# A change to a kernel

A Trainium2 kernel in raw Bass. Each change is traced through the code before it is run; then its result is given, and at the end why.

## The inputs

From the reference program:

~~~python
D_MODEL = 1024
BATCH = 1
SEQ = 512
DEPTH = 2
DEC_BATCH = 8
DEC_SEQ = 16
PAST_LEN = 256
CHUNK = 64
Q_BLOCK = 128
N_EVEN = (DEPTH + 1) // 2
N_ODD = DEPTH // 2
ALPHA = (2 * DEPTH) ** 0.25
BETA = (8 * DEPTH) ** -0.25
EPS = 1e-5
NEG_INF = -1e30
MLA_HEADS = 8
Q_LORA = 256
KV_LORA = 128
MLA_NOPE_DIM = 64
MLA_ROPE_DIM = 32
MLA_QK_DIM = MLA_NOPE_DIM + MLA_ROPE_DIM
MLA_V_DIM = 64
MLA_ROPE_THETA = 10000.0
MLA_W = MLA_HEADS * MLA_V_DIM
DIFF_HEADS = 4
DIFF_HD = 64
DIFF_ROT = DIFF_HD // 4
ROPE_THETA = 500000.0
DIFF_W = DIFF_HEADS * 2 * DIFF_HD
SB_HEADS = 16
SB_HD = 64
SB_W = SB_HEADS * SB_HD
EVEN_SECTIONS = (Q_LORA, KV_LORA, MLA_ROPE_DIM, MLA_W, DIFF_W, DIFF_W, DIFF_W, DIFF_W)
EVEN_IN = Q_LORA + KV_LORA + MLA_ROPE_DIM + MLA_W + 4 * DIFF_W
EVEN_OUT = MLA_W + DIFF_W
DV_START = Q_LORA + KV_LORA + MLA_ROPE_DIM + MLA_W + 2 * DIFF_W
kernel_name = 'hybrid_stream_mla_diff_stickbreak_step'
~~~

The reference program's inputs, by name, type and shape:

~~~text
x_prompt: float32 [1, 512, 1024]
x_sample: float32 [8, 16, 1024]
cache_mla_ckv: float32 [1, 8, 256, 128]
cache_mla_krope: float32 [1, 8, 256, 32]
cache_diff_k: float32 [1, 8, 256, 4, 2, 64]
cache_diff_v: float32 [1, 8, 256, 4, 128]
cache_sb_k: float32 [1, 8, 256, 16, 64]
cache_sb_v: float32 [1, 8, 256, 16, 64]
w_in_even: float32 [1, 1024, 2976]
q_norm_g: float32 [1, 256]
w_uq: float32 [1, 256, 768]
kv_norm_g: float32 [1, 128]
w_uk: float32 [1, 128, 8, 64]
w_uv: float32 [1, 128, 8, 64]
diff_lambda_q: float32 [1, 2, 64]
diff_lambda_k: float32 [1, 2, 64]
diff_subln_g: float32 [1, 128]
w_out_even: float32 [1, 1024, 1024]
ln_even_g: float32 [1, 1024]
ln_even_b: float32 [1, 1024]
w_in_odd: float32 [1, 1024, 4096]
w_out_odd: float32 [1, 1024, 1024]
ln_odd_g: float32 [1, 1024]
ln_odd_b: float32 [1, 1024]
~~~

## The kernel

This version passes the check below. Parts that the changes do not touch are left out, as marked.

~~~python
from contextlib import ExitStack
import math
import numpy as np
import concourse.bass as bass
from concourse import mybir
F32 = mybir.dt.float32
BF16 = mybir.dt.bfloat16
ALU = mybir.AluOpType
ACT = mybir.ActivationFunctionType
AX_X = mybir.AxisListType.X
P = 128
D = 1024
KD = D // P
SEQ, STREAMS, NEW, PAST = 512, 8, 16, 256
PT_TILES = SEQ // P
TILES = PT_TILES + 1
S_TILE = PT_TILES
TOK = TILES * P
CKV_SLOTS = 2
STAGES = 3
F32R = mybir.dt.float32r
MASKS = 2 * P + NEW
SMALL = 13
ALPHA = 4 ** 0.25
EPS = 1e-5
MH, NOPE, ROT, MV = 8, 64, 32, 64
QK = NOPE + ROT
QL, KVL = 256, 128
SEC_A = QL + KVL + ROT
DH, HD, DROT = 4, 64, 16
MLA_W = MH * MV
DIFF_W = DH * 2 * HD
LAM_INIT = 0.8 - 0.6 * math.exp(-0.3 * 0)
MLA_SCALE = QK ** -0.5
HEAD_SCALE = HD ** -0.5
GROUPS, GH = 4, 4
GW = GH * HD
DIFF_ROWS = DH * 2 * NEW
QUAD = 2 * NEW
def pipeline(steps, fillers, place, after=None, ahead=None):
    jobs, done, later = [], 0, {}
    turns = len(steps) + 3
    def between(i, here):
        nonlocal done
        if place != here:
            return []
        want = len(fillers) * (i + 1) // turns
        out = [job for bundle in fillers[done:want] for job in bundle]
        done = want
        return later.pop(i, []) + out if place == "end" else out + later.pop(i, [])
    for job in (ahead(steps[0]) if ahead else []):
        jobs.append(job)
    for i in range(turns):
        if i < len(steps):
            jobs.append(("score", steps[i]))
            if steps[i][0] == "D":
                jobs.append(("score2", steps[i]))
            if ahead and i + 1 < len(steps):
                jobs += ahead(steps[i + 1])
        if 1 <= i <= len(steps):
            jobs.append(("weigh", steps[i - 1]))
        jobs += between(i, "turn")
        if 2 <= i < len(steps) + 2:
            jobs.append(("turn", steps[i - 2]))
            if steps[i - 2][0] == "B":
                jobs.append(("turn2", steps[i - 2]))
        jobs += between(i, "value")
        if 3 <= i:
            jobs.append(("value", steps[i - 3]))
            for turns_on, job in (after(steps[i - 3]) if after else []):
                later.setdefault(i + turns_on, []).append(job)
        if i < len(steps) and steps[i][0] in ("B", "BS"):
            jobs.append(("stick", steps[i]))
        jobs += between(i, "end")
    for i in sorted(later):
        jobs += later[i]
    return jobs
def mingle(prompt, samples):
    n = len(prompt) // len(samples)
    return [s for i, one in enumerate(samples) for s in prompt[i * n:(i + 1) * n] + [one]]
HALF = 256
QUARTERS = 4
SECTIONS = [name + i for name in ("A", "G", "dk", "dv", "dq", "gd", "out00", "out01") for i in "01"]
for _g in range(GROUPS):
    SECTIONS += [f"k{_g}", f"v{_g}", f"q{_g}", f"g{_g}"]
SECTIONS += ["out100", "out101", "out110", "out111"]
def convert(*sections):
    return [("cvt", QUARTERS * SECTIONS.index(s) + k) for s in sections for k in range(QUARTERS)]
def beside(bundles, conversions):
    n = len(bundles)
    return [b + conversions[len(conversions) * i // n:len(conversions) * (i + 1) // n] for i, b in enumerate(bundles)]
def flat_jobs(bundles):
    return [job for bundle in bundles for job in bundle]
COMPLETE = (0, 1, 2)
def out_blocks(job):
    _, layer, part, t, _ = job
    if part == 0:
        return range(0, 4)
    if layer == 0 or t in COMPLETE:
        return range(4, 8)
    return range(4, 6) if part == 1 else range(6, 8)
def last_part(layer, t):
    return 1 if layer == 0 or t in COMPLETE else 2
def make_schedule():
    tiles = range(TILES)
    jobs = [("xT", 0, t, h) for t in tiles for h in range(2)] + convert("A0", "A1")
    jobs += [("A", t, 0) for t in tiles]
    jobs += flat_jobs(beside([[("A", t, 1)] for t in tiles], convert("G0"))) + convert("G1") + [("rms",)]
    jobs += [("G", t, 0) for t in tiles]
    jobs += flat_jobs(beside([[("G", t, 1)] for t in tiles], convert("dk0")))
    jobs += [("latT", t) for t in tiles] + [("lam",)]
# ... lines 112 to 119 left out
    fill = [[("clear",), ("dk", 0)]]
# ... lines 121 to 123 left out
    fill += beside([[("dv", t, 0)] for t in tiles], convert("dv1"))
    fill += beside([[("dv", t, 1)] for t in tiles], convert("dq0"))
    fill += [convert("dq1")[:2], convert("dq1")[2:], [("dq", S_TILE)], [("dq", 0)]]
    steps = mingle([("M", t, h) for t in range(PT_TILES) for h in range(MH)], [("MS", b) for b in range(STREAMS)])
    jobs += pipeline(steps, fill, "end", ahead=lambda s: [("cacheT",) + s] if s[0] == "MS" else [])
    jobs += [("dqT", S_TILE), ("dqT", 0), ("om",), ("qblocks",)]
    fill = []
# ... lines 131 to 134 left out
    steps = mingle([("D", t, h) for t in range(PT_TILES) for h in range(DH)], [("DS", b) for b in range(STREAMS)])
    jobs += pipeline(
        steps, fill, "end",
        ahead=lambda s: [("cacheT",) + s + (k,) for k in range(2)] if s[0] == "DS" else [],
        after=lambda s: [(1, ("dsT", s[1]))] if s[0] == "DS" else [(1, ("post", s[1]))] if s[2] == DH - 1 else [])
    jobs += [("gd", S_TILE), ("gate", 3), ("od",)]
    jobs += flat_jobs(beside([[("ogT", t, 0)] for t in tiles], convert("out000")))
# ... lines 142 to 155 left out
    jobs += [("shift", 0, S_TILE)]
    def project(g):
        if g:
            keys = [[("k", g, 0)]] + [[("k", g, t), ("kT", g, t - 1)] for t in tiles[1:]]
        else:
            keys = [[("k", g, 0), ("xT", 1, 2, 0), ("xT", 1, 2, 1)], [("k", g, 1), ("kT", g, 0), ("xT", 1, 3, 0), ("xT", 1, 3, 1)],
                    [("k", g, 2), ("kT", g, 1)], [("k", g, 3), ("kT", g, 2)]]
        fill = beside(keys, convert(f"v{g}"))
        values = [[("v", g, t)] for t in tiles]
        if g:
            values[0] += [("kT", g, S_TILE)]
            fill += beside(values, convert(f"q{g}"))
        else:
            fill += values[:2] + [[("kT", g, 3), ("xT", 1, S_TILE, 0), ("xT", 1, S_TILE, 1), ("k", g, S_TILE)]]
            values[2] += [("kT", g, S_TILE)]
            fill += beside(values[2:], convert(f"q{g}"))
        fill += beside([[("q", g, blk, part)] for blk in range(2) for part in range(2)], convert(f"g{g}"))
        gates = [[("g", g, 0, 0)], [("g", g, 0, 1), ("sig", g, 0)], [("g", g, 1, 0), ("silu", g, 0)], [("g", g, 1, 1), ("sig", g, 1)]]
        return fill + beside(gates, convert(f"k{g + 1}" if g + 1 < GROUPS else "out100")) + [[("silu", g, 1)]]
    jobs += flat_jobs(project(0))
    for g in range(GROUPS):
        jobs += [("gblocks", g)]
        steps = mingle([("B", g, t, blk) for t in range(PT_TILES) for blk in range(2)],
                       [("BS", g, p) for p in range(STREAMS // 2)])
        if g + 1 < GROUPS:
            fill = project(g + 1)
        else:
            fill = [[("ocvt", 0), ("ocvt", 1)], [("ocvt", 2), ("ocvt", 3)]]
            fill += beside([[("out", 1, 0, t, 0)] for t in tiles], convert("out101"))
            fill += beside([[("out", 1, 0, t, 1)] for t in tiles], convert("out110") + [("ocvt", 4), ("ocvt", 5)])
            fill += beside([[("out", 1, 1, t, 0)] for t in (0, 1)], convert("out111"))
            fill += [[("out", 1, 1, 0, 1), ("ln", 1, 0)], [("shift", 1, 0), ("out", 1, 1, 1, 1), ("ln", 1, 1)]]
            fill += [[("shift", 1, 1), ("out", 1, 1, 2, 0)], [("out", 1, 1, 2, 1), ("ln", 1, 2)]]
            fill += [[("shift", 1, 2), ("out", 1, 1, 3, 0), ("out", 1, 1, 3, 1)], [("out", 1, 1, S_TILE, 0), ("out", 1, 1, S_TILE, 1)]]
        jobs += pipeline(
            steps, fill, "value",
            ahead=lambda s: [("cacheT",) + s + (k,) for k in range(2)] if s[0] == "BS" else [],
            after=lambda s: [(1, ("bsT", s[1], s[2]))] if s[0] == "BS"
            else [(1, ("otile", s[2]))] if s[1] == GROUPS - 1 and s[3] == 1 else [])
    jobs += [("otile", S_TILE)]
    for t in (3, S_TILE):
        jobs += [("out", 1, 2, t, 0), ("out", 1, 2, t, 1), ("ln", 1, t)]
    jobs += [("shift", 1, 3), ("shift", 1, S_TILE)]
    return jobs
SLOTS = {"pair0": (0, 1), "pair1": (2, 3), "turn0": (4,), "turn1": (5,), "value0": (6,), "proj0": (7,),
         "score0": (0,), "score1": (1,), "turn2": (2,), "proj1": (3,)}
PLAIN = {"proj": ("proj0", "proj1"), "score": ("score0", "score1"), "turn": ("turn0", "turn1", "turn2"), "value": ("value0",)}
PAIRED = {"proj": ("proj0",), "score": ("pair0", "pair1"), "turn": ("turn0", "turn1"), "value": ("value0",)}
RING_OF = {}
for _k in ("A", "G", "uq", "kn", "vm", "qa", "dq", "dk", "dv", "gd", "om", "out", "k", "v", "q", "g"):
    RING_OF[_k] = "proj"
for _k in ("xT", "latT", "qT", "wukT", "dqT", "dkT", "cacheT", "turn", "turn2", "ogT", "od", "kT", "dsT", "bsT"):
    RING_OF[_k] = "turn"
for _k in ("score", "score2"):
    RING_OF[_k] = "score"
RING_OF["value"] = "value"
def sections_of(job):
    kind = job[0]
    if kind in ("A", "G", "dv"):
        return [f"{kind}{job[2]}"]
    if kind in ("dk", "dq", "gd"):
        return [kind + "0", kind + "1"]
    if kind in ("k", "v", "q", "g"):
        return [f"{kind}{job[1]}"]
    if kind == "out":
        return [f"out{job[1]}{min(job[2], 1)}{job[4]}"]
    return []
def assign_banks(schedule):
    pairs = [i for i, j in enumerate(schedule) if j[0] in ("score", "value") and j[1][0] in ("B", "BS")]
    uses, turns, holder, where = {s: 0 for s in SLOTS}, {}, {}, {}
    for i, job in enumerate(schedule):
        ring = RING_OF.get(job[0])
        if ring:
            slots = (PAIRED if pairs[0] <= i <= pairs[-1] else PLAIN)[ring]
            n = turns.get(slots, 0)
            turns[slots] = n + 1
            slot = slots[n % len(slots)]
            uses[slot] += 1
            before = sorted({holder[b] for b in SLOTS[slot] if b in holder})
            where[job] = (slot, uses[slot], before)
            for b in SLOTS[slot]:
                holder[b] = (slot, uses[slot])
    return where
def turn_blocks(step):
    if step[0] in ("M", "D"):
        return [(j * P, P) for j in range(step[1] + 1)]
    if step[0] == "B":
        return [(j * P, P) for j in range(step[2] + 1)]
    return [(0, P), (P, P), (PAST, NEW)]
def width(step):
    a, n = turn_blocks(step)[-1]
    return a + n
def trunk_kernel(nc, a, out):
    schedule = make_schedule()
    where = assign_banks(schedule)
    steps = [j[1] for j in schedule if j[0] == "score"]
# ... lines 252 to 255 left out
    def sem(name):
        return ctx.enter_context(nc.semaphore(name))
    def alloc(stack, name, shape, dt=F32):
        return stack.enter_context(nc.sbuf_tensor(name, [P] + shape, dt))
    with ctx:
        def sb(name, shape, dt=F32):
            return alloc(ctx, name, shape, dt)
# ... lines 263 to 272 left out
        latT = work8[:, :, :].rearrange("p a b -> p (a b)")[:, 0:3 * TOK].rearrange("p (a b) -> p a b", a=3)
# ... lines 274 to 289 left out
        dv = alloc(l0, "dv", [TILES, DIFF_W])
        dkT = alloc(l0, "dkT", [DH, TOK])
        mlaK = alloc(l0, "mlaK", [MH, SEQ])
        vm = alloc(l0, "vm", [PT_TILES, MLA_W])
        uq = alloc(l0, "uq", [2, MH * QK])
# ... lines 295 to 314 left out
        qT = x_sb[:, :, :].rearrange("p a b -> p (a b)").rearrange("p (h n) -> p h n", h=MH)
# ... lines 316 to 319 left out
        qa = flat(work8)[:, 0:1024].rearrange("p (b n) -> p b n", b=STREAMS)
        wukT = flat(probs)[:, 512:1536].rearrange("p (h n) -> p h n", h=MH)
# ... lines 322 to 324 left out
        dqT = flat(x_sb)[:, 0:DH * TOK].rearrange("p (h n) -> p h n", h=DH)
# ... lines 326 to 338 left out
        kT = alloc(l1, "kT", [2, 2, TOK])
# ... lines 340 to 346 left out
        k_cT = alloc(l1, "k_cT", [2, 2, PAST])
# ... lines 348 to 352 left out
        pair = [ctx.enter_context(nc.psum_tensor(f"pair{i}", [P, 2, 512], F32)) for i in range(2)]
        bank = {b: ctx.enter_context(nc.psum_tensor(b, [P, 512], F32)) for b in ("turn0", "turn1", "value0", "proj0")}
# ... lines 355 to 390 left out
        def ps(job):
            return bank[where[job][0]]
        def score_view(job):
            s = job[1]
            return ps(job)[:, :, 0:width(s)] if s[0] == "B" else ps(job)[:, 0, 0:width(s)]
        def stick_view(s):
            p = probs1[:, nth[s] % 3, :, 0:width(s)]
            return p if s[0] == "B" else p[:, 0, :]
        def wait_filled(eng, job):
            eng.wait_ge(filled[where[job][0]], where[job][1])
        def wait_drained(eng, job):
            eng.wait_ge(drained[where[job][0]], where[job][1])
        def wait_bank(eng, job):
            for b, n in where[job][2]:
                eng.wait_ge(drained[b], n)
        def tok(t):
            return slice(t * P, (t + 1) * P)
        def new(b):
            return slice(SEQ + b * NEW, SEQ + (b + 1) * NEW)
        def ordinal(kinds, pick=lambda j: True):
            js = [j for j in schedule if j[0] in kinds and pick(j)]
            return {j: i + 1 for i, j in enumerate(js)}
# ... lines 413 to 417 left out
        ocvt_no = ordinal(("ocvt", "otile"))
        kn_no = ordinal(("k",))
        blocks_no = ordinal(("qblocks", "gblocks"))
        oval_no = ordinal(("value",), lambda j: j[1][0] in ("DS", "BS"))
        oval_jobs = list(oval_no)
        oval_turns = {j[1]: ("dsT", j[1][1]) if j[1][0] == "DS" else ("bsT",) + j[1][1:] for j in oval_jobs}
        exp_no = {s: i + 1 for i, s in enumerate(
            j for j in schedule if j[0] in ("score", "score2") and j[1][0] in ("M", "MS", "D", "DS"))}
        weigh_no = {s: i + 1 for i, s in enumerate(s for s in exp_steps if s[0] != "M")}
        units = {}
        for j in schedule:
            for sec in sections_of(j):
                units.setdefault(sec, [j, j])[1] = j
        stick_no = {s: i + 1 for i, s in enumerate(sb_steps)}
        w0 = a["w_in_even"].rearrange("a k c -> (a k) c")
        w1 = a["w_in_odd"].rearrange("a k c -> (a k) c")
        wo = [a["w_out_even"].rearrange("a k c -> (a k) c"), a["w_out_odd"].rearrange("a k c -> (a k) c")]
        x_p = a["x_prompt"].rearrange("b (t p) d -> p (b t) d", p=P)
        x_s = a["x_sample"].rearrange("b q d -> (b q) d")
        ckv_cache = a["cache_mla_ckv"].rearrange("a b (h p) c -> p (a b) h c", p=P)
        kr_cache = a["cache_mla_krope"].rearrange("a b (h p) c -> p (a b h) c", p=P)
        dk_cache = a["cache_diff_k"].rearrange("a b (h p) n i d -> p (a b) h (n i d)", p=P)
        dv_cache = a["cache_diff_v"].rearrange("a b (h p) n d -> p (a b) h (n d)", p=P)
        sk_cache = a["cache_sb_k"].rearrange("a b (h p) n d -> p (a b) h (n d)", p=P)
        sv_cache = a["cache_sb_v"].rearrange("a b (h p) n d -> p (a b) h (n d)", p=P)
        y_p = out[0].rearrange("b (t p) d -> t p (b d)", p=P)
        y_s = out[1].rearrange("b q d -> (b q) d")
# ... lines 445 to 458 left out
        def _(sp):
            C_Q, C_G = SEC_A + MLA_W, SEC_A
# ... lines 461 to 498 left out
            def load_diff_k(b):
                sp.dma_start(dk_c[:, b % 2, :, :], dk_cache[:, b, :, :]).then_inc(dk_in[b % 2], 16)
            def load_diff_v(b):
                sp.dma_start(dv_c[:, b % 2, :, :], dv_cache[:, b, :, :]).then_inc(dv_in[b % 2], 16)
            def load_diff_new(b):
                sp.dma_start(newv[0:NEW, :], dv_s[b * NEW:(b + 1) * NEW, :]).then_inc(newv_in, 16)
            def load_latent_new(b):
                sp.dma_start(newckv[0:NEW, b % 2, :], ckv_s[b * NEW:(b + 1) * NEW, :]).then_inc(newckv_in[b % 2], 16)
            def load_stick_k(g, b):
                sp.dma_start(k_c[:, b % 2, :, :], sk_cache[:, b, :, g * GW:(g + 1) * GW]).then_inc(kc_in[b % 2], 16)
            def load_stick_v(g, b):
                sp.dma_start(v_c[:, b % 2, :, :], sv_cache[:, b, :, g * GW:(g + 1) * GW]).then_inc(vc_in[b % 2], 16)
                if b == 0:
                    sp.wait_ge(stored_v[g], 16)
                sp.dma_start(newv1[0:NEW, b % 2, :],
                             sv_s[b * NEW:(b + 1) * NEW, g * GW:(g + 1) * GW]).then_inc(vc_in[b % 2], 16)
            last_m = ("value", ("MS", STREAMS - 1))
            last_diff_score = [j for j in schedule if j[0] == "score2"][-1]
            last_value_before, last_samples_before = ("value", ("B", GROUPS - 2, PT_TILES - 1, 1)), ("value", ("BS", GROUPS - 2, STREAMS // 2 - 1))
            def reload_x(tiles_):
                for t in tiles_:
                    src = x_p[:, t, :] if t < PT_TILES else x_s
                    sp.dma_start(x_sb[:, t, :], src).then_inc(xres_in[t], 16)
            for job in schedule:
                kind = job[0]
                if kind == "cvt" and job[1] + STAGES < QUARTERS * len(SECTIONS):
                    sp.wait_ge(cvt_done, job[1] + 1)
                    load_quarter(job[1] + STAGES)
                if kind == "latT" and job[1] == S_TILE:
                    sp.wait_ge(stored_ckv, 16 * 2)
                    for b in range(2):
# ... lines 530 to 566 left out
                if job == ("q", 0, 1, 1):
                    for b in range(2):
                        load_stick_v(0, b)
                if kind in ("cacheT", "value"):
                    stick = job[2:4] if job[1] == "BS" and job[4] == 1 else job[1][1:] if job[1][0] == "BS" else None
                    if stick:
                        g, pair = stick
                        g, pair = (g, pair + 1) if pair + 1 < STREAMS // 2 else (g + 1, 0)
                        if g < GROUPS:
                            wait_filled(sp, job)
                            for b in (2 * pair, 2 * pair + 1):
                                (load_stick_k if kind == "cacheT" else load_stick_v)(g, b)
                if job == ("ocvt", 3):
                    wait_filled(sp, last_value_before)
                    wait_filled(sp, last_samples_before)
                    sp.wait_ge(stored_vn[0], 16 * PT_TILES * GROUPS // 2)
                    sp.wait_ge(stored_v[GROUPS - 2], 16)
                    for i, name in enumerate(("ln_odd_g", "ln_odd_b")):
                        sp.dma_start(gains1[i], a[name].rearrange("a c -> (a c)").partition_broadcast(P)).then_inc(gains1_in, 16)
        @block.gpsimd
        def _(pool):
            nc.gpsimd.memset(minus_half[:, :], -0.5).then_inc(pool_step, 1)
            pool.wait_ge(pool_step, 1)
            total = 0
            for job in schedule:
                kind = job[0]
                if kind == "rms":
# ... lines 594 to 598 left out
                    pool.wait_ge(stored_ckv, 32)
                    pool.dma_start(ckv_p, lat[:, 0:PT_TILES, QL:QL + KVL]).then_inc(stored_ckv, 16)
                    pool.dma_start(kr_p, lat[:, 0:PT_TILES, QL + KVL:]).then_inc(stored_ckv, 16)
                elif kind == "dk":
                    t = job[1]
# ... lines 604 to 606 left out
                elif kind == "dv" and job[2] == 1:
                    t = job[1]
                    wait_drained(pool, ("dv", t, 0))
                    wait_drained(pool, job)
                    if t < PT_TILES:
                        total += 16
                        pool.dma_start(dv_p[t], dv[:, t, :]).then_inc(stored, 16)
                    else:
                        pool.dma_start(dv_s, dv[:, t, :]).then_inc(stored_dv, 16)
                elif kind == "post":
                    pool.wait_ge(pow_in, pow_no[job])
# ... lines 618 to 622 left out
                elif kind == "shift":
# ... lines 624 to 629 left out
                    if layer == 1:
                        pool.wait_ge(ln_done, n)
                        total += 16
                        pool.dma_start(y_p[t] if t < PT_TILES else y_s, x_sb[:, t, :]).then_inc(stored, 16)
                elif kind in ("k", "v"):
                    _, g, t = job
# ... lines 636 to 641 left out
                    else:
                        pool.dma_start(v_out[:, cols], v_n[:, g % 2, t, :]).then_inc(
                            stored_vn[g % 2] if t < PT_TILES else stored_v[g], 16)
            pool.wait_ge(stored, total)
            pool.wait_ge(stored_ckv, 64)
            pool.wait_ge(stored_dv, 16)
            for g in range(GROUPS):
                pool.wait_ge(stored_v[g], 16)
            for i in range(2):
                pool.wait_ge(stored_kn[i], 16 * TILES * GROUPS // 2)
                pool.wait_ge(stored_vn[i], 16 * PT_TILES * GROUPS // 2)
            pool.wait_ge(stored_rot[0], 16 * 3)
            pool.wait_ge(stored_rot[1], 16 * 2)
        @block.tensor
        def _(pe):
            def mm(o, l, r, first, last):
                return nc.tensor.matmul(o, l, r, start=first, stop=last)
            def product(o, sta, mov, first, last):
                (s_hi, s_lo), (m_hi, m_lo) = sta, mov
                mm(o, s_hi, m_hi, first, False)
                mm(o, s_hi, m_lo, False, False)
                return mm(o, s_lo, m_hi, False, last)
            def x_block(k, cols):
                return xT_hi[:, k, cols], xT_lo[:, k, cols]
            def w_block(sec, c0, n):
                slot = SECTIONS.index(sec) % 2
                return w_hi[:, slot, c0:c0 + n], w_lo[:, slot, c0:c0 + n]
            def wait_quarter(job, sec, quarter):
                if units[sec][0] == job:
                    pe.wait_ge(cvt_done, QUARTERS * SECTIONS.index(sec) + quarter + 1)
            def project(job, t):
                wait_bank(pe, job)
                for i, sec in enumerate(sections_of(job)):
                    n = SEC_A - HALF if sec == "A1" else HALF
                    for k in range(KD):
                        wait_quarter(job, sec, k // 2)
                        m = product(ps(job)[:, i * HALF:i * HALF + n], x_block(k, tok(t)), w_block(sec, k * HALF, n),
                                    k == 0, k == KD - 1)
                m.then_inc(filled[where[job][0]], 1)
            def transposes(job, pieces):
                wait_bank(pe, job)
                for c0, src in pieces:
                    r, c = src.shape
                    i = nc.tensor.transpose(ps(job)[0:c, c0:c0 + r], src, ident[0:r, 0:r])
                i.then_inc(filled[where[job][0]], 1)
            pe.wait_ge(consts_in, 16)
            for job in schedule:
                kind = job[0]
                done = filled[where[job][0]] if job in where else None
                if kind == "xT":
# ... lines 692 to 694 left out
                    else:
                        pe.wait_ge(ln_done, ln_no[("ln", 0, t)])
                    transposes(job, [(i * P, x_sb[:, t, (4 * h + i) * P:(4 * h + i + 1) * P]) for i in range(4)])
                elif kind == "A":
                    for h in range(2):
                        wait_drained(pe, ("xT", 0, job[1], h))
                    project(job, job[1])
                elif kind in ("G", "dq", "dk", "dv", "gd"):
# ... lines 703 to 708 left out
                elif kind == "uq":
                    _, t, h = job
                    wait_drained(pe, ("latT", t))
                    pe.wait_ge(small_in, 16 * SMALL)
                    wait_bank(pe, job)
# ... lines 714 to 721 left out
                elif kind == "kn":
                    h = job[1]
                    for t in range(PT_TILES):
                        wait_drained(pe, ("latT", t))
                    wait_bank(pe, job)
                    mm(ps(job)[0:NOPE, :], w_uk[:, h * NOPE:(h + 1) * NOPE], latT[:, 2, 0:SEQ], True, True).then_inc(done, 1)
                elif kind == "vm":
                    wait_bank(pe, job)
                    mm(ps(job)[:, :], latT[:, 2, tok(job[1])], w_uv[:, :], True, True).then_inc(done, 1)
                elif kind == "wukT":
                    transposes(job, [(i * P, w_uk[:, (4 * job[1] + i) * NOPE:(4 * job[1] + i + 1) * NOPE]) for i in range(4)])
                elif kind == "qa":
                    wait_drained(pe, ("wukT", job[1]))
                    wait_drained(pe, ("qT", S_TILE, job[1]))
                    wait_bank(pe, job)
                    for i in range(4):
# ... lines 738 to 765 left out
                elif kind in ("score", "score2"):
# ... lines 767 to 770 left out
                    if s[0] == "M":
                        _, t, h = s
                        for j in range(4):
                            wait_drained(pe, ("kn", h))
                            wait_drained(pe, ("latT", j))
                        for i in range(2):
                            wait_drained(pe, ("qT", t, i))
# ... lines 778 to 789 left out
                    elif s[0] == "D":
                        _, t, h = s
                        r = slice(HD * (kind == "score2"), HD * (kind == "score2") + HD)
                        for j in range(t + 1):
                            wait_drained(pe, ("dkT", j))
                        wait_drained(pe, ("dqT", t))
                        mm(o[:, 0:n], dqT[r, h, tok(t)], dkT[r, h, 0:n], True, False)
                        mm(o[:, n - P:n], identb[:, :], mask_chunk[:, :], False, True).then_inc(done, 1)
                    elif s[0] == "DS":
                        b = s[1]
                        for i in range(2):
                            wait_drained(pe, ("cacheT",) + s + (i,))
                        wait_drained(pe, ("dkT", S_TILE))
                        pe.wait_ge(blocks_done, blocks_no[("qblocks",)])
                        for h in range(DH):
# ... lines 805 to 808 left out
                    elif s[0] == "B":
                        _, g, t, blk = s
                        for j in range(t + 1):
                            wait_drained(pe, ("kT", g, j))
                        for part in range(2):
                            wait_drained(pe, ("q", g, blk, part))
# ... lines 815 to 820 left out
                    else:
                        _, g, pair = s
                        o = o[:, 0, :]
                        wait_drained(pe, ("kT", g, S_TILE))
                        pe.wait_ge(blocks_done, blocks_no[("gblocks", g)])
                        for i in range(2):
                            wait_drained(pe, ("cacheT",) + s + (i,))
                        quads = [(2 * pair + i, blk, slice((2 * i + blk) * QUAD, (2 * i + blk + 1) * QUAD))
                                 for i in range(2) for blk in range(2)]
# ... lines 830 to 836 left out
                elif kind == "turn":
                    s = job[1]
                    wait_bank(pe, job)
                    if s[0] == "M":
                        wait_drained(pe, ("score", s))
                    elif s in weigh_no:
                        pe.wait_ge(weigh_done, weigh_no[s])
# ... lines 844 to 857 left out
                elif kind == "value":
                    s = job[1]
                    wait_bank(pe, job)
                    wait_drained(pe, ("turn", s))
                    o, w = ps(job), wT1[:, nth[s] % 2, 0, :] if s in stick_no else wT[:, nth[s] % 2, :]
                    blocks = turn_blocks(s)
                    last = len(blocks) - 1
                    if s[0] == "M":
                        h = s[2]
                        for j in range(last + 1):
                            wait_drained(pe, ("vm", j))
                            m = mm(o[:, 0:MV], w[:, tok(j)], vm[:, j, h * MV:(h + 1) * MV], j == 0, j == last)
                    elif s[0] == "MS":
# ... lines 871 to 875 left out
                    elif s[0] == "D":
                        h = s[2]
                        for j in range(last + 1):
                            wait_drained(pe, ("dv", j, h // 2))
                            m = mm(o[:, 0:P], w[:, tok(j)], dv[:, j, h * P:(h + 1) * P], j == 0, j == last)
                    elif s[0] == "DS":
# ... lines 882 to 892 left out
                    elif s[0] == "B":
                        _, g, t, blk = s
                        wait_drained(pe, ("turn2", s))
                        for j in range(last + 1):
                            wait_drained(pe, ("v", g, j))
# ... lines 898 to 916 left out
                elif kind in ("dsT", "bsT"):
                    value = ("value", (kind[:2].upper(),) + job[1:])
                    n = oval_no[value]
                    wait_drained(pe, value)
                    transposes(job, [(0, oval[:, (n - 1) % 2, :])])
                elif kind == "om":
                    wait_drained(pe, ("value", ("MS", STREAMS - 1)))
                    wait_bank(pe, job)
                    for h in range(MH):
                        m = mm(ps(job)[:, h * MV:(h + 1) * MV], o_mlaT[:, h, :], w_uv[:, h * MV:(h + 1) * MV], True, True)
                    m.then_inc(done, 1)
                elif kind == "od":
                    wait_drained(pe, ("dsT", STREAMS - 1))
                    transposes(job, [(h * P, od_T[:, h, :]) for h in range(DH)])
                elif kind == "ogT":
                    _, t, h = job
                    if h == 0:
                        wait_drained(pe, ("value", ("M", t, MH - 1)) if t < PT_TILES else ("om",))
                    else:
                        pe.wait_ge(post_done, t + 1)
                    src = gates if h == 0 else od_n
                    transposes(job, [(i * P, src[:, t, i * P:(i + 1) * P]) for i in range(4)])
                elif kind == "out":
                    _, layer, part, t, h = job
                    if layer == 0:
                        wait_drained(pe, ("ogT", t, part))
                    else:
                        pe.wait_ge(ocvt_done, ocvt_no[("ocvt", 4 * part + 3 if part == 0 else 5)])
                        if part == last_part(layer, t):
                            pe.wait_ge(ocvt_done, ocvt_no[("otile", t)])
                    wait_bank(pe, job)
                    sec = sections_of(job)[0]
# ... lines 949 to 953 left out
                elif kind in ("k", "v"):
                    _, g, t = job
                    for h in range(2):
                        wait_drained(pe, ("xT", 1, t, h))
                    project(job, t)
                elif kind == "kT":
# ... lines 960 to 971 left out
        def transposed(job):
            h, t = (job[3], job[2]) if job[0] == "xT" else (job[2], job[1])
            ks = slice(4 * h, 4 * h + 4)
            return (lambda buf: buf[:, ks, tok(t)]), ps(job)[:, :].rearrange("p (k n) -> p k n", k=4)
        def words_of(n):
            if SECTIONS[n // QUARTERS] != "A1":
                return lambda buf: buf
            return lambda buf: buf.rearrange("p (k c) -> p k c", k=2)[:, :, 0:SEC_A - HALF]
        def heads_of(job):
            if job[0] == "otile":
                return slice(2 * GROUPS - 2, 2 * GROUPS), tok(job[1])
            return slice(job[1], job[1] + 1), slice(0, TOK)
        def wait_heads(eng, job):
            wait_filled(eng, units[f"g{GROUPS - 1}"][1])
            g = GROUPS - 1 if job[0] == "otile" else job[1] // 2
            if job != ("otile", S_TILE):
                t = job[1] if job[0] == "otile" else PT_TILES - 1
                wait_drained(eng, ("value", ("B", g, t, 1)))
            if job[0] == "ocvt" or job[1] == S_TILE:
                wait_drained(eng, ("bsT", g, STREAMS // 2 - 1))
        @block.scalar
        def _(act):
            steps_done = [0]
            def link(ins):
                steps_done[0] += 1
                ins.then_inc(act_step, 1)
                act.wait_ge(act_step, steps_done[0])
            for job in schedule:
                kind = job[0]
                done = drained[where[job][0]] if job in where else None
# ... lines 1002 to 1013 left out
                elif kind in ("ocvt", "otile"):
# ... lines 1015 to 1024 left out
                elif kind == "gd":
                    wait_filled(act, job)
                    if job[1] == 0:
                        wait_filled(act, ("dqT", PT_TILES - 1))
                    if job[1] >= 2:
                        act.wait_ge(post_done, job[1] - 1)
                    nc.scalar.activation(rot[:, job[1] % 2, :], ps(job)[:, :], ACT.Silu).then_inc(done, 1)
                elif kind == "uq":
                    _, t, h = job
                    wait_filled(act, job)
                    n = MH * QK // 2
                    nc.scalar.copy(uq[:, t % 2, h * n:(h + 1) * n], ps(job)[:, 0:n]).then_inc(done, 1)
                elif kind == "qT":
                    _, t, h = job
                    wait_filled(act, job)
                    src = ps(job)[:, :].rearrange("p (k n) -> p k n", k=4)
                    if t < PT_TILES:
                        nc.scalar.mul(qT[0:QK, 4 * h:4 * h + 4, tok(t)], src[0:QK], MLA_SCALE).then_inc(done, 1)
                    else:
                        nc.scalar.mul(qT[0:NOPE, 4 * h:4 * h + 4, tok(t)], src[0:NOPE], MLA_SCALE)
# ... lines 1045 to 1047 left out
                elif kind == "vm":
                    wait_filled(act, job)
                    nc.scalar.copy(vm[:, job[1], :], ps(job)[:, :]).then_inc(done, 1)
                elif kind == "qa":
                    wait_filled(act, job)
# ... lines 1053 to 1065 left out
                elif kind == "dv":
                    wait_filled(act, job)
                    nc.scalar.copy(dv[:, job[1], job[2] * HALF:(job[2] + 1) * HALF], ps(job)[:, 0:HALF]).then_inc(done, 1)
                elif kind == "cacheT" and job[1] == "DS" or kind == "cacheT" and job[1] == "BS" and job[4] == 0:
                    wait_filled(act, job)
# ... lines 1071 to 1082 left out
                elif kind == "score":
                    s = job[1]
                    e, z = stick_view(s), score_view(job)
                    if stick_no[s] > 3:
                        last = sb_steps[stick_no[s] - 4]
                        wait_filled(act, ("turn2" if last[0] == "B" else "turn", last))
                    wait_filled(act, job)
                    link(nc.scalar.activation(e, z, ACT.Abs))
                    link(nc.scalar.activation(e, e, ACT.Exp, scale=-1.0))
                    nc.scalar.activation(e, e, ACT.Ln, bias=1.0).then_inc(soft_done, 1)
                elif kind == "weigh" and job[1] in stick_no:
                    s = job[1]
                    p = stick_view(s)
                    wait_drained(act, ("score", s))
                    nc.scalar.activation(p, p, ACT.Exp).then_inc(stick_done, 1)
                elif kind == "turn" and job[1][0] == "B":
# ... lines 1099 to 1132 left out
                elif kind == "v":
                    _, g, t = job
                    wait_filled(act, job)
                    if g >= 2 and t == 0:
                        act.wait_ge(stored_vn[g % 2], 16 * PT_TILES * (g // 2))
                        act.wait_ge(stored_v[g - 2], 16)
                    nc.scalar.copy(v_n[:, g % 2, t, :], ps(job)[:, 0:GW]).then_inc(done, 1)
                elif kind == "q":
                    _, g, blk, part = job
                    wait_filled(act, job)
                    nc.scalar.mul(qT1[:, g % 2, blk, part * TOK // 2:(part + 1) * TOK // 2], ps(job)[:, 0:TOK // 2],
                                  HEAD_SCALE).then_inc(done, 1)
                elif kind == "g":
                    _, g, blk, part = job
                    wait_filled(act, job)
                    if g >= 2:
                        wait_drained(act, ("value", ("B", g - 2, PT_TILES - 1, 1)))
                        wait_drained(act, ("bsT", g - 2, STREAMS // 2 - 1))
                    nc.scalar.copy(gT[:, g % 2, blk, part * TOK // 2:(part + 1) * TOK // 2], ps(job)[:, 0:TOK // 2]).then_inc(done, 1)
                elif kind == "sig":
                    _, g, blk = job
                    for part in range(2):
                        wait_drained(act, ("g", g, blk, part))
                    if gate_no[job] > 1:
                        act.wait_ge(gates_done, gate_no[job] - 1)
                    link(nc.scalar.activation(gtmp, gT[:, g % 2, blk, :], ACT.Abs))
                    link(nc.scalar.activation(gtmp, gtmp, ACT.Exp, scale=-1.0))
                    nc.scalar.activation(gtmp, gtmp, ACT.Ln, bias=1.0).then_inc(gate_e, 1)
                elif kind == "silu":
# ... lines 1162 to 1170 left out
        def _(dve):
            v = nc.vector
            steps_done = [0]
            def link(ins):
                steps_done[0] += 1
                ins.then_inc(dve_step, 1)
                dve.wait_ge(dve_step, steps_done[0])
            def rotate(x1, x2, cos, sin, t1, t2):
                v.tensor_tensor(t1, x1, sin, ALU.mult)
                link(v.tensor_tensor(t2, x2, sin, ALU.mult))
                v.tensor_tensor(x1, x1, cos, ALU.mult)
                link(v.tensor_tensor(x2, x2, cos, ALU.mult))
                link(v.tensor_tensor(x1, x1, t2, ALU.subtract))
                return v.tensor_tensor(x2, x2, t1, ALU.add)
            v.memset(kr_c[:, 0:2 * ROT], 0.0).then_inc(setup_done, 1)
            for job in schedule:
# ... lines 1187 to 1199 left out
                elif kind in ("ocvt", "otile"):
# ... lines 1201 to 1253 left out
                elif kind == "uqrope":
                    t = job[1]
                    for h in range(2):
                        wait_drained(dve, ("uq", t, h))
                    if t:
                        dve.wait_ge(uq_done, t)
# ... lines 1260 to 1285 left out
                elif kind == "dkT":
                    wait_filled(dve, job)
                    v.tensor_copy(dkT[:, :, tok(job[1])], ps(job)[:, :].rearrange("p (k n) -> p k n", k=4)).then_inc(done, 1)
                elif kind == "cacheT" and job[1] == "MS":
                    b = job[2]
# ... lines 1291 to 1297 left out
                elif kind in ("score", "score2") and ("score", job[1]) in exp_no:
# ... lines 1299 to 1301 left out
                    wait_filled(dve, job)
                    v.tensor_reduce(st[:, 0, r:r + 1], ps(job)[:, 0:width(s)], AX_X, ALU.max, negate=True).then_inc(max_done, 1)
                elif kind == "stick":
                    s = job[1]
# ... lines 1306 to 1312 left out
                    link(i)
                    v.tensor_tensor(e, z, e, ALU.subtract).then_inc(drained[where[("score", s)][0]], 1)
                elif kind == "weigh" and job[1] in weigh_no:
                    s = job[1]
                    n, r = width(s), nth[s] % 8
                    p = probs[:, nth[s] % 3, 0:n]
                    wait_drained(dve, ("score", s))
                    if s[0] == "D":
                        wait_drained(dve, ("score2", s))
                    link(v.reciprocal(coef[:, 0, r:r + 1], stats[:, 1, r:r + 1]))
                    if s[0] == "MS":
                        v.tensor_scalar(p, p, coef[:, 0, r:r + 1], None, ALU.mult).then_inc(weigh_done, 1)
                    elif s[0] == "D":
                        p2 = probs2[:, nth[s] % 2, 0:n]
# ... lines 1327 to 1468 left out
_INS = ['x_prompt', 'x_sample', 'cache_mla_ckv', 'cache_mla_krope', 'cache_diff_k', 'cache_diff_v', 'cache_sb_k',
# ... lines 1470 to 1472 left out
_OUTS = [(1, SEQ, D), (STREAMS, NEW, D), (1, 1, SEQ, KVL), (1, 1, SEQ, ROT), (1, 1, SEQ, DH, 2, HD),
# ... lines 1474 to 1487 left out
    def rope(rot, theta):
        half = rot // 2
        inv = np.exp(np.float32(-math.log(theta)) * np.arange(half, dtype=np.float32) * np.float32(2.0 / rot))
        ang = pos[:, None] * inv[None, :].astype(np.float32)
        both = np.concatenate([np.cos(ang), np.sin(ang)], 1).astype(np.float32)
        return np.ascontiguousarray(both.reshape(TILES, P, rot).transpose(1, 0, 2))
    return {"c_ident": np.eye(P, dtype=np.float32), "c_masks": masks, "c_sel": sel, "c_sign": sign,
            "c_ropem": rope(ROT, 10000.0), "c_roped": rope(DROT, 500000.0)}
def kernel(**inputs):
# ... lines 1497 to 1500 left out
    for name, x in list((n, inputs[n]) for n in _INS) + list(shape_constants().items()):
        x = np.ascontiguousarray(x)
        arrays[f"in_{name}_dram"] = x
        aps[name] = nc.dram_tensor(f"in_{name}_dram", x.shape, mybir.dt.from_np(x.dtype), kind="ExternalInput").ap()
    outs = [nc.dram_tensor(f"out_{i}_dram", shape, F32, kind="ExternalOutput").ap() for i, shape in enumerate(_OUTS)]
# ... lines 1506 to 1509 left out
~~~

## The check

Each version is built for the chip and then run in the instruction-level simulator with its race detector on. The run must end, and the outputs must be finite and agree with the reference within bounds. A version can fail by a data race, a semaphore race, a deadlock, NaN or inf, wrong values, a read of memory that it has not written, or a refusal by the build. The simulator fills memory that was never written with NaN and refuses most reads of bytes that still belong to an earlier tile. The race detector takes semaphore waits and drains, with what follows from them, as order. Queue order serves between TensorE's matmuls and transposes, except in the row-tile case below; on another engine it does not order a compute instruction's write after an earlier compute instruction's read, whatever the distance. It also counts as data races, when nothing orders them, two engines on one PSUM bank and 32-partition quadrant, reads included; two matmuls from different row tiles of one tiling mode into one bank and quadrant; and two Pool instructions in which different Q7 cores both read or both write the same 16 partitions, the cores being counted from each operand's start partition. A wait on an engine's compute instruction covers its earlier compute instructions. Most reads of SBUF or PSUM bytes last written under another tensor's name are refused, padding included.

## Change 1, to the kernel above

~~~diff
--- before.py
+++ after.py
@@ -62,16 +62,61 @@
         jobs += between(i, "turn")
         if 2 <= i < len(steps) + 2:
             jobs.append(("turn", steps[i - 2]))
-            if steps[i - 2][0] == "B":
-                jobs.append(("turn2", steps[i - 2]))
         jobs += between(i, "value")
         if 3 <= i:
             jobs.append(("value", steps[i - 3]))
             for turns_on, job in (after(steps[i - 3]) if after else []):
                 later.setdefault(i + turns_on, []).append(job)
-        if i < len(steps) and steps[i][0] in ("B", "BS"):
-            jobs.append(("stick", steps[i]))
         jobs += between(i, "end")
+    for i in sorted(later):
+        jobs += later[i]
+    return jobs
+COST = {"k": 2.9, "v": 2.9, "q": 3.5, "g": 3.5, "out": 2.8, "kT": 0.25, "xT": 0.5}
+def cost(bundle):
+    return sum(COST.get(job[0], 0.0) for job in bundle)
+def share(bundles, room):
+    total, out, i, spent = sum(map(cost, bundles)), [], 0, 0.0
+    for k in range(len(room)):
+        want, turn = total * sum(room[:k + 1]) / sum(room), []
+        while i < len(bundles) and (k == len(room) - 1 or spent + cost(bundles[i]) / 2 <= want):
+            spent += cost(bundles[i])
+            turn.append(bundles[i])
+            i += 1
+        out.append(turn)
+    return out
+ROOM = {"3": 0.8, "0": 1.3, "S": 1.0, "2": 0.8, "1": 1.1}
+def stick_pipeline(steps, fills, after):
+    jobs, later = [], {}
+    samples = [j for j, s in enumerate(steps) if s[0] == "BS"]
+    for i in range(len(steps) + 3):
+        now = steps[i] if i < len(steps) else None
+        fill = fills[i] if i < len(fills) else []
+        if now and (i == 0 or now[1] != steps[i - 1][1]):
+            jobs.append(("gblocks", now[1]))
+        if now:
+            jobs.append(("score", now))
+        for bundle in fill[:1]:
+            jobs += bundle
+        if 2 <= i < len(steps) + 2:
+            s = steps[i - 2]
+            jobs.append(("turn", s))
+            if s[0] == "B":
+                jobs.append(("turn2", s))
+        for bundle in fill[1:]:
+            jobs += bundle
+        for j in samples:
+            if i == max([j - 2, 0] + [k for k in samples if k < j]):
+                jobs += [("cacheT",) + steps[j] + (k,) for k in range(2)]
+        jobs += later.pop(i, [])
+        if i >= 3:
+            s = steps[i - 3]
+            jobs.append(("value", s))
+            for turns_on, job in after(s):
+                later.setdefault(i + turns_on, []).append(job)
+        if 1 <= i <= len(steps):
+            jobs.append(("weigh", steps[i - 1]))
+        if now:
+            jobs.append(("stick", now))
     for i in sorted(later):
         jobs += later[i]
     return jobs
@@ -91,7 +136,7 @@
     return [b + conversions[len(conversions) * i // n:len(conversions) * (i + 1) // n] for i, b in enumerate(bundles)]
 def flat_jobs(bundles):
     return [job for bundle in bundles for job in bundle]
-COMPLETE = (0, 1, 2)
+COMPLETE = (1, 2, 3)
 def out_blocks(job):
     _, layer, part, t, _ = job
     if part == 0:
@@ -173,42 +218,40 @@
         gates = [[("g", g, 0, 0)], [("g", g, 0, 1), ("sig", g, 0)], [("g", g, 1, 0), ("silu", g, 0)], [("g", g, 1, 1), ("sig", g, 1)]]
         return fill + beside(gates, convert(f"k{g + 1}" if g + 1 < GROUPS else "out100")) + [[("silu", g, 1)]]
     jobs += flat_jobs(project(0))
+    steps, fills = [], []
     for g in range(GROUPS):
-        jobs += [("gblocks", g)]
-        steps = mingle([("B", g, t, blk) for t in range(PT_TILES) for blk in range(2)],
-                       [("BS", g, p) for p in range(STREAMS // 2)])
         if g + 1 < GROUPS:
-            fill = project(g + 1)
+            order = [(3, 0), (0, 0), (2, 0), (1, 0), (3, 1), (0, 1), (2, 1), (1, 1)]
+            steps += mingle([("B", g, t, blk) for t, blk in order], [("BS", g, p) for p in range(STREAMS // 2)])
+            fills += share(project(g + 1), [ROOM[s] for s in ("3", "0", "S", "2", "1", "S", "3", "0", "S", "2", "1", "S")])
         else:
+            for p, t in enumerate((3, 2, 1, 0)):
+                steps += [("BS", g, p), ("B", g, t, 0), ("B", g, t, 1)]
             fill = [[("ocvt", 0), ("ocvt", 1)], [("ocvt", 2), ("ocvt", 3)]]
             fill += beside([[("out", 1, 0, t, 0)] for t in tiles], convert("out101"))
             fill += beside([[("out", 1, 0, t, 1)] for t in tiles], convert("out110") + [("ocvt", 4), ("ocvt", 5)])
-            fill += beside([[("out", 1, 1, t, 0)] for t in (0, 1)], convert("out111"))
-            fill += [[("out", 1, 1, 0, 1), ("ln", 1, 0)], [("shift", 1, 0), ("out", 1, 1, 1, 1), ("ln", 1, 1)]]
-            fill += [[("shift", 1, 1), ("out", 1, 1, 2, 0)], [("out", 1, 1, 2, 1), ("ln", 1, 2)]]
-            fill += [[("shift", 1, 2), ("out", 1, 1, 3, 0), ("out", 1, 1, 3, 1)], [("out", 1, 1, S_TILE, 0), ("out", 1, 1, S_TILE, 1)]]
-        jobs += pipeline(
-            steps, fill, "value",
-            ahead=lambda s: [("cacheT",) + s + (k,) for k in range(2)] if s[0] == "BS" else [],
-            after=lambda s: [(1, ("bsT", s[1], s[2]))] if s[0] == "BS"
-            else [(1, ("otile", s[2]))] if s[1] == GROUPS - 1 and s[3] == 1 else [])
+            fill += beside([[("out", 1, 1, t, 0)] for t in (S_TILE, 3)], convert("out111"))
+            fill += [[("out", 1, 1, 3, 1), ("ln", 1, 3)], [("out", 1, 1, S_TILE, 1)], [("shift", 1, 3), ("out", 1, 1, 2, 0)]]
+            fill += [[("out", 1, 1, 2, 1), ("ln", 1, 2)], [("out", 1, 1, 0, 0)], [("shift", 1, 2), ("out", 1, 1, 0, 1)]]
+            fill += [[("out", 1, 1, 1, 0)], [("out", 1, 1, 1, 1), ("ln", 1, 1), ("shift", 1, 1)]]
+            fills += share(fill, [1.0] * 15)
+    jobs += stick_pipeline(
+        steps, fills,
+        lambda s: [(1, ("bsT", s[1], s[2]))] if s[0] == "BS" else [(1, ("otile", s[2]))] if s[1] == GROUPS - 1 and s[3] == 1 else [])
     jobs += [("otile", S_TILE)]
-    for t in (3, S_TILE):
+    for t in (S_TILE, 0):
         jobs += [("out", 1, 2, t, 0), ("out", 1, 2, t, 1), ("ln", 1, t)]
-    jobs += [("shift", 1, 3), ("shift", 1, S_TILE)]
+    jobs += [("shift", 1, S_TILE), ("shift", 1, 0)]
     return jobs
 SLOTS = {"pair0": (0, 1), "pair1": (2, 3), "turn0": (4,), "turn1": (5,), "value0": (6,), "proj0": (7,),
          "score0": (0,), "score1": (1,), "turn2": (2,), "proj1": (3,)}
-PLAIN = {"proj": ("proj0", "proj1"), "score": ("score0", "score1"), "turn": ("turn0", "turn1", "turn2"), "value": ("value0",)}
-PAIRED = {"proj": ("proj0",), "score": ("pair0", "pair1"), "turn": ("turn0", "turn1"), "value": ("value0",)}
-RING_OF = {}
-for _k in ("A", "G", "uq", "kn", "vm", "qa", "dq", "dk", "dv", "gd", "om", "out", "k", "v", "q", "g"):
-    RING_OF[_k] = "proj"
-for _k in ("xT", "latT", "qT", "wukT", "dqT", "dkT", "cacheT", "turn", "turn2", "ogT", "od", "kT", "dsT", "bsT"):
-    RING_OF[_k] = "turn"
-for _k in ("score", "score2"):
-    RING_OF[_k] = "score"
-RING_OF["value"] = "value"
+SHARED = ("turn0", "turn1", "value0", "proj0")
+PLAIN = {"score": ("score0", "score1"), "other": SHARED + ("proj1", "turn2")}
+PAIRED = {"score": ("pair0", "pair1"), "other": SHARED}
+RING_OF = {k: "score" for k in ("score", "score2")}
+for _k in ("A", "G", "uq", "kn", "vm", "qa", "dq", "dk", "dv", "gd", "om", "out", "k", "v", "q", "g", "xT", "latT", "qT", "wukT",
+           "dqT", "dkT", "cacheT", "turn", "turn2", "ogT", "od", "kT", "dsT", "bsT", "value"):
+    RING_OF[_k] = "other"
 def sections_of(job):
     kind = job[0]
     if kind in ("A", "G", "dv"):
@@ -221,7 +264,7 @@
         return [f"out{job[1]}{min(job[2], 1)}{job[4]}"]
     return []
 def assign_banks(schedule):
-    pairs = [i for i, j in enumerate(schedule) if j[0] in ("score", "value") and j[1][0] in ("B", "BS")]
+    pairs = [i for i, j in enumerate(schedule) if j[0] == "score" and j[1][0] in ("B", "BS")]
     uses, turns, holder, where = {s: 0 for s in SLOTS}, {}, {}, {}
     for i, job in enumerate(schedule):
         ring = RING_OF.get(job[0])
@@ -429,6 +472,7 @@
             for sec in sections_of(j):
                 units.setdefault(sec, [j, j])[1] = j
         stick_no = {s: i + 1 for i, s in enumerate(sb_steps)}
+        last_value = {j[1][1]: j for j in schedule if j[0] == "value" and j[1][0] == "B"}
         w0 = a["w_in_even"].rearrange("a k c -> (a k) c")
         w1 = a["w_in_odd"].rearrange("a k c -> (a k) c")
         wo = [a["w_out_even"].rearrange("a k c -> (a k) c"), a["w_out_odd"].rearrange("a k c -> (a k) c")]
@@ -514,7 +558,7 @@
                              sv_s[b * NEW:(b + 1) * NEW, g * GW:(g + 1) * GW]).then_inc(vc_in[b % 2], 16)
             last_m = ("value", ("MS", STREAMS - 1))
             last_diff_score = [j for j in schedule if j[0] == "score2"][-1]
-            last_value_before, last_samples_before = ("value", ("B", GROUPS - 2, PT_TILES - 1, 1)), ("value", ("BS", GROUPS - 2, STREAMS // 2 - 1))
+            last_samples_before = ("value", ("BS", GROUPS - 2, STREAMS // 2 - 1))
             def reload_x(tiles_):
                 for t in tiles_:
                     src = x_p[:, t, :] if t < PT_TILES else x_s
@@ -576,8 +620,8 @@
                             wait_filled(sp, job)
                             for b in (2 * pair, 2 * pair + 1):
                                 (load_stick_k if kind == "cacheT" else load_stick_v)(g, b)
-                if job == ("ocvt", 3):
-                    wait_filled(sp, last_value_before)
+                if job == ("ocvt", 5):
+                    wait_filled(sp, last_value[GROUPS - 2])
                     wait_filled(sp, last_samples_before)
                     sp.wait_ge(stored_vn[0], 16 * PT_TILES * GROUPS // 2)
                     sp.wait_ge(stored_v[GROUPS - 2], 16)
@@ -984,9 +1028,10 @@
         def wait_heads(eng, job):
             wait_filled(eng, units[f"g{GROUPS - 1}"][1])
             g = GROUPS - 1 if job[0] == "otile" else job[1] // 2
-            if job != ("otile", S_TILE):
-                t = job[1] if job[0] == "otile" else PT_TILES - 1
-                wait_drained(eng, ("value", ("B", g, t, 1)))
+            if job[0] == "ocvt":
+                wait_drained(eng, last_value[g])
+            elif job[1] < S_TILE:
+                wait_drained(eng, ("value", ("B", g, job[1], 1)))
             if job[0] == "ocvt" or job[1] == S_TILE:
                 wait_drained(eng, ("bsT", g, STREAMS // 2 - 1))
         @block.scalar
@@ -1146,7 +1191,7 @@
                     _, g, blk, part = job
                     wait_filled(act, job)
                     if g >= 2:
-                        wait_drained(act, ("value", ("B", g - 2, PT_TILES - 1, 1)))
+                        wait_drained(act, last_value[g - 2])
                         wait_drained(act, ("bsT", g - 2, STREAMS // 2 - 1))
                     nc.scalar.copy(gT[:, g % 2, blk, part * TOK // 2:(part + 1) * TOK // 2], ps(job)[:, 0:TOK // 2]).then_inc(done, 1)
                 elif kind == "sig":
~~~

### Trace

1. Hunks in order.
 - `pipeline` loses its B/BS branches.
 - New `share` and `stick_pipeline` run all four groups as one pipeline of 48 steps. A trip emits gblocks, score(i), first fill bundle, turn(i-2), other fills, cacheT, bsT/otile, value(i-3), weigh(i-1), stick(i).
 - `COMPLETE` becomes (1, 2, 3), and group 3's tiles run 3, 2, 1, 0.
 - PSUM: every non-score job joins one ring, six slots in `PLAIN` and four in `PAIRED`. `pairs` now ends at the last score rather than the last value.
 - `last_value` is by schedule order. The gains load moves from ocvt 3 to ocvt 5. `wait_heads` and the `g` wait use `last_value`.

2. Could a drained semaphore be met by the wrong increment, as ACT and DVE both drain one bank? `wait_bank` makes PE wait for the previous holder's count, `wait_filled` makes the drainer wait for PE, and the drainer then increments. Uses n and n+1 of a slot are therefore chained, so the counts stay ordered.

3. Ring at the start of `PAIRED`. The first B score takes pair0 (banks 0, 1) and waits for score0/score1. The second takes pair1 (banks 2, 3) and waits for turn2 and proj1. Their holders are earlier jobs whose drains also come earlier in the schedule.

4. Ring at the end, the suspicious place. Steps number 3·12 + 12 = 48, so score(47) takes pair1 (47 mod 2 = 1), banks 2 and 3. Directly afterwards `PLAIN` applies, with proj1 on bank 3 and turn2 on bank 2. The drain of score(47) is DVE's `stick` at the end of trip 47. Would a job between them land on proj1 or turn2? PE would then wait for that stick, while DVE might wait for PE's later fills.

5. The phase needs the number of `other` jobs before the first B score. Parts of `make_schedule` are left out, so counts come from job arguments and buffer shapes.
 - xT 10, A 10, G 10, latT 5, uq 10, qT 10, kn 8, vm 4, wukT 2, qa 2: 71.
 - dk 5, dkT 5, dv 10, dq 5, dqT 5, gd 5: 106.
 - M/MS: turn 40, value 40, cacheT 8; om 1: 195.
 - D/DS: turn 24, value 24, cacheT 16, dsT 8; od 1: 268.
 - ogT 10, out 20, xT of layer 1 10, project(0) 5+5+5+4+4 = 23: 331.
 331 mod 6 = 1, so the next slots are turn1, value0, proj0, then proj1.

6. Jobs between score(47) and stick(47). The fill has 20 out bundles of 2.8 over 15 turns, and turn k ends with floor(4(k+1)/3 + 0.5) taken. For k=10 that is 15 and for k=11 it is 16, so trip 47 carries one out. Step 45 is BS, giving one turn and no turn2, and value(44) is the third. No bsT or otile falls there, since value(43) was blk 0. These three take turn1, value0 and proj0. The next job, trip 48's out, gets proj1 after stick(47) in the schedule. The transition closes with no slot to spare.

7. Other backward waits. score(i) on a pair needs stick(i-2); weigh(i-1) needs stick(i-1); turn(i-2) needs weigh(i-2), done in trip i-1; ACT's reuse of `probs1` waits for turn of step i-3, from trip i-1. All are earlier in the schedule.

8. Does project(g+1) overwrite double buffers that group g-1 still reads? Steps of g-1 have values until trip 12g+2. `v_n[:, g % 2, t, :]` is written by ACT after `wait_filled` and, at t=0, the stores only. Share: total 58.25, wants 3.88, 10.19, 15.05, 18.93. k0 takes one key bundle, k1 two, k2 two (spent 15.5); the first value bundle needs 17.075, so it falls in k3, trip 12g+3. Its fill follows value(BS) of trip 12g+2 on PE. The Trainium skill's TensorE page says matmuls start and complete in program order, so the overwrite is ordered. For `kT` and `qT1`, group g-1's scores ended in trip 12g-1, and the fills come later. `gT` waits on `last_value[g - 2]` and the last bsT.

9. gblocks(12g) comes before the next score but after stick(12g-1). DVE's stick and ACT's score both follow PE's fill of that BS score, and gblocks is not among Pool's printed kinds. Its own lines are left out; either of those engines is already ordered after the old reads.

10. cacheT. Samples at 2, 5, 8, 11 get trips 0, 3, 6, 9; sample 14 gets 12; sample 36 gets max(34, 35) = 35, after score(35); 39 gets 37. The cacheT fill therefore follows the prior BS score on PE. Loads advance on cacheT k=1 and on value: value(35) in trip 38 triggers v loads for value(36) in trip 39. `stored_v[g]` belongs to fills already scheduled.

11. Group 3 outputs. ocvt 0–3 fall in trip 36, after the last `g` of project(3). ocvt 4 and 5 ride with out number 10, turn k=7, trip 43; last_value[2] is value(34) in trip 37 and bsT(2,3) is in trip 39. Otiles: tile 3 trip 42, tile 2 trip 45, tile 1 trip 48. Their first part-1 outs are number 12 (trip 44), 15 (46) and 19 (49). Tile 0's otile is appended after trip 50 and used by part 2; S follows bsT(3,3) of trip 49. S and 0 use blocks 4–5 then 6–7, matching `COMPLETE`.

12. Weight slots: out111 (slot 1) is converted beside outs 11 and 12, after out101's last use at number 10, and before out number 13. `units` finds the new first users by schedule order.

13. Gains load: `wait_filled(sp, last_value[GROUPS - 2])` and `last_samples_before` both stay explicit. ln order 3, 2, 1, S, 0 matches the shifts.

14. Does a value wait lose coverage, with values spread over banks? otile t waits only for blk 1's value. If one engine drains all B values, that wait covers blk 0, as the check states; those drain lines are left out. The same holds for `("M", t, MH - 1)` before ogT.

15. Stale PSUM: the first ten xT jobs cycle all six slots with 4×128 columns by 128 rows, so no bank can be read unwritten by a job that fills only part of it.

16. Weighing: no printed line yields a fault. The riskiest access is reuse of banks 2 and 3 after score(47); trip 47's single out, by `share(fill, [1.0] * 15)`, with phase 1, closes it. The residual risks are a miscount there, giving a hang, and unseen value drains. The forecast is that the version passes.

Verdict before the run: it passes the check (chance of passing: 73 in 100).

### Result

The version passed the check.

## Why change 1 passed

A near version failed with a data race:

~~~text
RaceCondition: Single-core race (core 0)
WRITE(k_cT) without proper synchronization with prior op READ(k_cT) which is PE instruction #5132, but this WRITE is only synchronized with PE instructions through #5125.
Prior Instruction I-8211 :  PE Matmult wait:S[drained_value0]>=101 out=[dt.float32@pair1_set:[[1024, 32], [1, 256]]] in=[dt.float32@k_cT_set:[[1024, 128], [1, 256]], dt.float32@qblk1_set+384:[[512, 128], [1, 32]]] start_tensor_calc=True stop_tensor_calc=True tile_size=(128, 32) tile_position=(0, 0) 
[cut]
~~~

From that version to this one:

~~~diff
--- before.py
+++ after.py
@@ -85,7 +85,8 @@
         out.append(turn)
     return out
-ROOM = {"3": 0.5, "2": 0.8, "1": 1.1, "0": 1.4, "S": 1.2}
+ROOM = {"3": 0.8, "0": 1.3, "S": 1.0, "2": 0.8, "1": 1.1}
 def stick_pipeline(steps, fills, after):
     jobs, later = [], {}
+    samples = [j for j, s in enumerate(steps) if s[0] == "BS"]
     for i in range(len(steps) + 3):
         now = steps[i] if i < len(steps) else None
@@ -104,6 +105,7 @@
         for bundle in fill[1:]:
             jobs += bundle
-        if i + 2 < len(steps) and steps[i + 2][0] == "BS":
-            jobs += [("cacheT",) + steps[i + 2] + (k,) for k in range(2)]
+        for j in samples:
+            if i == max([j - 2, 0] + [k for k in samples if k < j]):
+                jobs += [("cacheT",) + steps[j] + (k,) for k in range(2)]
         jobs += later.pop(i, [])
         if i >= 3:
@@ -229,9 +231,8 @@
             fill += beside([[("out", 1, 0, t, 0)] for t in tiles], convert("out101"))
             fill += beside([[("out", 1, 0, t, 1)] for t in tiles], convert("out110") + [("ocvt", 4), ("ocvt", 5)])
-            fill += beside([[("out", 1, 1, t, 0)] for t in (3, 2)], convert("out111"))
-            fill += [[("out", 1, 1, 3, 1), ("ln", 1, 3)], [("out", 1, 1, 2, 1), ("shift", 1, 3), ("ln", 1, 2)]]
-            fill += [[("out", 1, 1, 1, 0), ("shift", 1, 2)], [("out", 1, 1, 1, 1), ("ln", 1, 1)]]
-            fill += [[("out", 1, 1, S_TILE, 0)], [("out", 1, 1, S_TILE, 1)]]
-            fill += [[("shift", 1, 1), ("out", 1, 1, 0, 0)], [("out", 1, 1, 0, 1)]]
+            fill += beside([[("out", 1, 1, t, 0)] for t in (S_TILE, 3)], convert("out111"))
+            fill += [[("out", 1, 1, 3, 1), ("ln", 1, 3)], [("out", 1, 1, S_TILE, 1)], [("shift", 1, 3), ("out", 1, 1, 2, 0)]]
+            fill += [[("out", 1, 1, 2, 1), ("ln", 1, 2)], [("out", 1, 1, 0, 0)], [("shift", 1, 2), ("out", 1, 1, 0, 1)]]
+            fill += [[("out", 1, 1, 1, 0)], [("out", 1, 1, 1, 1), ("ln", 1, 1), ("shift", 1, 1)]]
             fills += share(fill, [1.0] * 15)
     jobs += stick_pipeline(
~~~

The likeliest break was the transposed key cache `k_cT`. Running the four groups as one pipeline, with group 3 now opening on a sample, makes two sample steps neighbours: step 35 ends group 2 and step 36 opens group 3.

The near version emitted `cacheT` for step i + 2 in trip i. So `cacheT` of step 36 fell in trip 34, ahead of score(35) in trip 35. Its drain writes `k_cT` after a wait on its own transposes, which covers only PE instructions up to them; score(35) reads the older keys later.

The message says this: the read is PE #5132, the write is synchronized only through #5125. It does not name the steps. It must be step 35: only for step 36 does the near version's `cacheT` go ahead of the earlier sample's score, and the matmul writes `pair1`, which odd steps take.

This version emits `cacheT` of sample j in trip `max([j - 2, 0] + [k for k in samples if k < j])`. For step 36 that gives max(34, 35) = 35, and score(35) comes earlier in that trip. The fill wait before the drain then covers the read: by the check's text a wait on an engine's compute instruction covers its earlier compute instructions, and the PSUM page of the Trainium skill has matmuls start and complete in program order. Other samples lie three or more steps after the previous one, or start the list, so j − 2 (or 0) already suffices.

On the chip (not run) the near order could feed score(35) the wrong keys.

The trace in hindsight. The forecast was right. Step 10 decided it: "36 gets max(34, 35) = 35, after score(35)". Step 16 instead ranked banks 2 and 3 after score(47) as the riskiest access; the near version's failure was in `k_cT`.

No step's conclusion is found false, but step 15's "no bank" is wider than its argument: the six slots are banks 2 to 7, while banks 0 and 1 take only scores and are not covered by the `xT` jobs. The recount agrees: 331 mod 6 = 1, three jobs between score(47) and stick(47), `project` total 58.25, trips 42, 45 and 48 for the otiles.

Steps 5, 9 and 14 rest partly on left-out lines: job counts, the engine behind gblocks, the value drains. The pass settles for the simulator that none of these brings a race or a hang; it does not confirm each count, nor settle the chip.

To carry over. When separate pipelines are joined into one, recheck each prefetch with a fixed lead where two users of the same buffer become neighbours: if the writer waits only on its own fill, the refill must be issued after the previous user's read, so that the writer's wait covers it.
